# Filler matmuls on the tensor engine before the expert loop and around the down projection of the smallest expert class

A Trainium2 kernel in raw Bass, reviewed for correctness before it was run.

## The reference

~~~python
import jax, jax.numpy as jnp
from jax import lax
import numpy as np
D_MODEL = 1024
BATCH = 1
SEQ = 256
DEPTH = 1
HEAD_DIM = 64
DIL_GROUPS = ((128, 1), (512, 4), (2048, 16))
DIL_HEADS_PER_GROUP = 4
DIL_HEADS = DIL_HEADS_PER_GROUP * len(DIL_GROUPS)
DIL_OUT = DIL_HEADS_PER_GROUP * HEAD_DIM
SB_HEADS = 8
SB_OUT = SB_HEADS * HEAD_DIM
ROPE_THETA = 500000.0
ROPE_DIMS = HEAD_DIM // 4
Q_BLOCK = 128
N_EXPERTS = 32
TOP_K = 4
D_EXPERT = D_MODEL
SWIGLU_ALPHA = 1.702
SWIGLU_LIMIT = 7.0
MOE_BLOCK = 256
NORM_EPS = 1e-6
NEG_INF = -1e30
IN_COLS = 3 * DIL_HEADS * HEAD_DIM + 3 * SB_HEADS * HEAD_DIM + 2 * D_MODEL
kernel_name = "hybrid_dilated_stickbreaking_moe_layer"
def rms_norm(x, gain):
    xf = x.astype(jnp.float32)
    y = xf * lax.rsqrt(jnp.mean(xf * xf, axis=-1, keepdims=True) + NORM_EPS)
    return (y * gain.astype(jnp.float32)).astype(x.dtype)
def partial_rope(t, positions):
    half = ROPE_DIMS // 2
    inv_freq = ROPE_THETA ** (-(jnp.arange(half, dtype=jnp.float32) * 2.0 / ROPE_DIMS))
    ang = positions.astype(jnp.float32)[..., None] * inv_freq
    cos = jnp.cos(ang)[:, :, None, :]
    sin = jnp.sin(ang)[:, :, None, :]
    tr = t[..., :ROPE_DIMS].astype(jnp.float32)
    t1, t2 = tr[..., :half], tr[..., half:]
    rot = jnp.concatenate([t1 * cos - t2 * sin, t2 * cos + t1 * sin], axis=-1)
    return jnp.concatenate([rot.astype(t.dtype), t[..., ROPE_DIMS:]], axis=-1)
def dilated_group_attention(q, k, v, window, dilation):
    b, s, h, hd = q.shape
    r = dilation
    n_back = window // dilation
    length = s // r
    nb = -(-length // Q_BLOCK)
    lp = nb * Q_BLOCK
    def to_sub(t):
        t = t.reshape(b, length, r, h, hd).transpose(0, 2, 1, 3, 4)
        t = jnp.pad(t, ((0, 0), (0, 0), (0, lp - length), (0, 0), (0, 0)))
        return t.reshape(b, r, nb, Q_BLOCK, h, hd).astype(jnp.float32)
    def with_prev(t):
        prev = jnp.pad(t, ((0, 0), (0, 0), (1, 0), (0, 0), (0, 0), (0, 0)))[:, :, :-1]
        return jnp.concatenate([prev, t], axis=3)
    qs = to_sub(q)
    kc = with_prev(to_sub(k))
    vc = with_prev(to_sub(v))
    scores = jnp.einsum('brnqhd,brnkhd->brnhqk', qs, kc) * (hd ** -0.5)
    blk = jnp.arange(nb)[:, None, None]
    qi = jnp.arange(Q_BLOCK)[None, :, None] + Q_BLOCK
    ki = jnp.arange(2 * Q_BLOCK)[None, None, :]
    dist = qi - ki
    valid = (dist >= 0) & (dist <= n_back) & (blk * Q_BLOCK + ki - Q_BLOCK >= 0)
    scores = jnp.where(valid[None, None, :, None], scores, NEG_INF)
    m = jnp.max(scores, axis=-1, keepdims=True)
    p = jnp.exp(scores - m)
    den = jnp.sum(p, axis=-1)
    out = jnp.einsum('brnhqk,brnkhd->brnqhd', p, vc) / jnp.swapaxes(den, -1, -2)[..., None]
    lse = jnp.swapaxes(m[..., 0] + jnp.log(den), -1, -2)
    def from_sub(t):
        t = t.reshape((b, r, lp) + t.shape[4:])[:, :, :length]
        return jnp.swapaxes(t, 1, 2).reshape((b, s) + t.shape[3:])
    return from_sub(out), from_sub(lse)
def dilated_mixture(q, k, v):
    outs, lses = [], []
    for g, (window, dilation) in enumerate(DIL_GROUPS):
        sl = slice(g * DIL_HEADS_PER_GROUP, (g + 1) * DIL_HEADS_PER_GROUP)
        o, l = dilated_group_attention(q[:, :, sl], k[:, :, sl], v[:, :, sl], window, dilation)
        outs.append(o)
        lses.append(l)
    outs = jnp.stack(outs)
    alpha = jax.nn.softmax(jnp.stack(lses), axis=0)
    return jnp.sum(alpha[..., None] * outs, axis=0)
def stick_breaking_attention(q, k, v):
    b, s, h, hd = q.shape
    nb = s // Q_BLOCK
    qb = jnp.moveaxis(q.reshape(b, nb, Q_BLOCK, h, hd), 1, 0).astype(jnp.float32)
    kf = k.astype(jnp.float32)
    vf = v.astype(jnp.float32)
    key_idx = jnp.arange(s)
    def one_block(args):
        q_blk, i = args
        z = jnp.einsum('bqhd,bkhd->bhqk', q_blk, kf) * (hd ** -0.5)
        t = i * Q_BLOCK + jnp.arange(Q_BLOCK)
        causal = key_idx[None, :] < t[:, None]
        log_beta = jax.nn.log_sigmoid(z)
        log_not = jnp.where(causal, -jax.nn.softplus(z), 0.0)
        suffix = lax.cumsum(log_not, axis=3, reverse=True) - log_not
        weights = jnp.where(causal, jnp.exp(log_beta + suffix), 0.0)
        return jnp.einsum('bhqk,bkhd->bqhd', weights, vf)
    out = lax.map(one_block, (qb, jnp.arange(nb)))
    return jnp.moveaxis(out, 0, 1).reshape(b, s, h, hd)
def hybrid_mixer(h, positions, w_in, w_branch_a, w_branch_b, w_out):
    b, s, _ = h.shape
    widths = [DIL_HEADS * HEAD_DIM] * 3 + [SB_HEADS * HEAD_DIM] * 3 + [D_MODEL, D_MODEL]
    cuts = [int(v) for v in np.cumsum(widths)[:-1]]
    proj = h @ w_in
    qa, ka, va, qb, kb, vb, ga, gb = jnp.split(proj, cuts, axis=-1)
    qa = partial_rope(qa.reshape(b, s, DIL_HEADS, HEAD_DIM), positions)
    ka = partial_rope(ka.reshape(b, s, DIL_HEADS, HEAD_DIM), positions)
    va = va.reshape(b, s, DIL_HEADS, HEAD_DIM)
    ya = dilated_mixture(qa, ka, va).reshape(b, s, DIL_OUT).astype(h.dtype) @ w_branch_a
    yb = stick_breaking_attention(qb.reshape(b, s, SB_HEADS, HEAD_DIM),
                                  kb.reshape(b, s, SB_HEADS, HEAD_DIM),
                                  vb.reshape(b, s, SB_HEADS, HEAD_DIM)).reshape(b, s, SB_OUT).astype(h.dtype) @ w_branch_b
    merged = jax.nn.sigmoid(ga) * ya + jax.nn.sigmoid(gb) * yb
    return merged @ w_out
def clamped_swiglu(hu):
    x_glu = jnp.minimum(hu[..., ::2], SWIGLU_LIMIT)
    x_lin = jnp.clip(hu[..., 1::2], -SWIGLU_LIMIT, SWIGLU_LIMIT)
    return x_glu * jax.nn.sigmoid(SWIGLU_ALPHA * x_glu) * (x_lin + 1.0)
def moe_ffn(h, w_router, b_router, w_up, b_up, w_down, b_down):
    b, s, d = h.shape
    n_tok = b * s
    xf = h.reshape(n_tok, d)
    logits = (xf @ w_router + b_router).astype(jnp.float32)
    top_val, top_idx = lax.top_k(logits, TOP_K)
    top_w = jax.nn.softmax(top_val, axis=-1)
    n_assign = n_tok * TOP_K
    flat_e = top_idx.reshape(-1)
    flat_tok = jnp.arange(n_assign, dtype=jnp.int32) // TOP_K
    order = jnp.argsort(flat_e, stable=True)
    e_sorted = flat_e[order]
    counts = jnp.bincount(flat_e, length=N_EXPERTS)
    padded = (counts + MOE_BLOCK - 1) // MOE_BLOCK * MOE_BLOCK
    pad_end = jnp.cumsum(padded)
    pad_start = pad_end - padded
    start = jnp.cumsum(counts) - counts
    dest = pad_start[e_sorted] + jnp.arange(n_assign) - start[e_sorted]
    n_blocks = -(-n_assign // MOE_BLOCK) + N_EXPERTS
    n_slots = n_blocks * MOE_BLOCK
    tok_buf = jnp.full((n_slots,), n_tok, jnp.int32).at[dest].set(flat_tok[order])
    gate_buf = jnp.zeros((n_slots,), jnp.float32).at[dest].set(top_w.reshape(-1)[order])
    block_expert = jnp.minimum(jnp.searchsorted(pad_end, jnp.arange(n_blocks) * MOE_BLOCK, side='right'),
                               N_EXPERTS - 1)
    x_pad = jnp.concatenate([xf, jnp.zeros((1, d), xf.dtype)], axis=0)
    def expert_chunk(args):
        toks, e = args
        hu = x_pad[toks] @ w_up[e] + b_up[e]
        return clamped_swiglu(hu) @ w_down[e] + b_down[e]
    ys = lax.map(expert_chunk, (tok_buf.reshape(n_blocks, MOE_BLOCK), block_expert))
    ys = ys.reshape(n_slots, d).astype(jnp.float32) * gate_buf[:, None]
    out = jnp.zeros((n_tok + 1, d), jnp.float32).at[tok_buf].add(ys)[:n_tok]
    return out.reshape(b, s, d).astype(h.dtype)
def setup_inputs(seed: int = 0) -> dict:
    key = jax.random.key(seed)
    ks = jax.random.split(key, 24)
    def normal(k, shape, scale):
        return jax.random.normal(k, shape, jnp.float32) * scale
    L, D, E, F = DEPTH, D_MODEL, N_EXPERTS, D_EXPERT
    positions = (jnp.arange(SEQ, dtype=jnp.int32)[None, :]
                 + jax.random.randint(ks[2], (BATCH, 1), 0, 4096, dtype=jnp.int32))
    return {
        "x": normal(ks[0], (BATCH, SEQ, D), 1.0),
        "c": normal(ks[1], (BATCH, D), 1.0),
        "positions": positions,
        "ada_w": normal(ks[3], (L, D, 6 * D), D ** -0.5),
        "ada_b": normal(ks[4], (L, 6 * D), 0.01),
        "norm_mix_pre": 1.0 + normal(ks[5], (L, D), 0.05),
        "norm_mix_post": 1.0 + normal(ks[6], (L, D), 0.05),
        "norm_ffn_pre": 1.0 + normal(ks[7], (L, D), 0.05),
        "norm_ffn_post": 1.0 + normal(ks[8], (L, D), 0.05),
        "w_in": normal(ks[9], (L, D, IN_COLS), D ** -0.5),
        "w_branch_a": normal(ks[10], (L, DIL_OUT, D), DIL_OUT ** -0.5),
        "w_branch_b": normal(ks[11], (L, SB_OUT, D), SB_OUT ** -0.5),
        "w_out": normal(ks[12], (L, D, D), D ** -0.5),
        "w_router": normal(ks[13], (L, D, E), D ** -0.5),
        "b_router": normal(ks[14], (L, E), 0.01),
        "w_up": normal(ks[15], (L, E, D, 2 * F), D ** -0.5),
        "b_up": normal(ks[16], (L, E, 2 * F), 0.01),
        "w_down": normal(ks[17], (L, E, F, D), F ** -0.5),
        "b_down": normal(ks[18], (L, E, D), 0.01),
    }
def reference(x, c, positions, ada_w, ada_b, norm_mix_pre, norm_mix_post, norm_ffn_pre, norm_ffn_post,
              w_in, w_branch_a, w_branch_b, w_out, w_router, b_router, w_up, b_up, w_down, b_down):
    for layer in range(DEPTH):
        mod = (jax.nn.silu(c) @ ada_w[layer] + ada_b[layer]).astype(x.dtype)
        shift1, scale1, gate1, shift2, scale2, gate2 = jnp.split(mod[:, None, :], 6, axis=-1)
        h = rms_norm(x, norm_mix_pre[layer]) * (1.0 + scale1) + shift1
        y = hybrid_mixer(h, positions, w_in[layer], w_branch_a[layer], w_branch_b[layer], w_out[layer])
        x = (x + gate1 * rms_norm(y, norm_mix_post[layer])).astype(x.dtype)
        h = rms_norm(x, norm_ffn_pre[layer]) * (1.0 + scale2) + shift2
        y = moe_ffn(h, w_router[layer], b_router[layer], w_up[layer], b_up[layer], w_down[layer], b_down[layer])
        x = (x + gate2 * rms_norm(y, norm_ffn_post[layer])).astype(x.dtype)
    return x
_drawn_inputs = setup_inputs
def setup_inputs(seed=0):
    import zlib
    import numpy as np
    out = dict(_drawn_inputs(seed))
    spreads = {}
    factors = {'b_up': 8.0, 'b_down': 8.0}
    for name, (base, spread) in spreads.items():
        noise = np.random.default_rng([zlib.crc32(name.encode()), seed]).standard_normal(out[name].shape)
        drawn = base * np.exp(spread * noise) if base else spread * noise
        out[name] = __import__('jax').numpy.asarray(drawn.astype(out[name].dtype))
    for name, factor in factors.items():
        out[name] = (out[name] * factor).astype(out[name].dtype)
    return out
~~~

## The kernel before

This version passed the check below.

Parts that the change does not touch are left out, as marked.

~~~python
from contextlib import ExitStack
import numpy as np
import concourse.bass as bass
from concourse import mybir
ALU = mybir.AluOpType
ACT = mybir.ActivationFunctionType
F32 = mybir.dt.float32
I32 = mybir.dt.int32
AX_X = mybir.AxisListType.X
ds = bass.ds
P = 128
D = 1024
KT = D // P
T = 256
TT = T // P
HD = 64
NG, SLOTS = 3, 4
DIL_W = NG * SLOTS * HD
SB_H = 8
SB_W = SB_H * HD
QA, KA, VA = 0, DIL_W, 2 * DIL_W
QB = 3 * DIL_W
KB, VB = QB + SB_W, QB + 2 * SB_W
GA = QB + 3 * SB_W
GB = GA + D
HALF = 8
E = 32
TOPK = 4
F = 1024
FT = F // P
LIMIT, ALPHA = 7.0, 1.702
EPS = 1e-6
SCALE = HD ** -0.5
NEG = -1e30
CW = 512
DQ = D // 4
RING = 6
UP_BY_WAY = {1: (0, 0, 0, 0), 2: (2, 2, 2, 2), 7: (4, 4, 3, 3), 8: (6, 6, 5, 5)}
DOWN_BY_WAY = {1: (1, 1, 1, 1), 2: (3, 3), 7: (5, 5, 4, 4), 8: (7, 7)}
HALF_SLOT = KT * CW // 2
PASSES = [[(4, 0)], [(2, 0)], [(2, 0), (4, 64)], [(1, 0)],
          [(1, 0), (4, 128)], [(1, 0), (2, 128)], [(1, 0), (1, 128)]]
CLASS_FROM = [33, 65, 97, 129, 161, 193]
NC = len(PASSES)
QUARTERS = 4
BEHIND = (1, 2, 4, 3, 5, 6)
SPILLED = [0, 0, 0, 0, 1, 2, 4]
TURN_BANKS = [[6], [4], [4, 5], [4, 6], [4, 5, 6], [4, 5, 6], [4, 5, 6, 7]]
GATHER_BANKS = [(5, 7), (6, 7), (7, 6), (5, 7), (7, 3), (7, 3), (3, 2)]
FIRST_BANKS = (4, 5)
EXTRA_BANKS = [[], [], [], [], [4], [4], [4, 5]]
MAX_X = 2
DOWN_BANKS = [[[4]], [[5]], [[4], [5]], [[4, 6]], [[4, 5], [6]], [[4, 5], [6]], [[4, 5], [6, 7]]]
MAX_U, MAX_T, MAX_D = 8, 4, 4
TRI = 384
# ... lines 56 to 67 left out
C_ID = 0
C_EPS = C_ID + P
C_SEL = C_EPS + 1
C_FREQ = C_SEL + 1
C_COLS = C_FREQ + HALF
R_ADAB, R_G = 0, 48
R_C = R_G + 4 * KT
R_N = R_C + KT
C_FIRST = C_COLS + R_N
C_ONE, C_LE, C_GE, C_ST, C_NG, C_IOTA = (C_FIRST + i * P for i in range(6))
C_MASK = C_IOTA + T
C_I32 = C_MASK + NG * P + NG * T
C_I64 = C_I32 + P
C_STACK = C_I64 + P
C_RANK = C_STACK + E
C_NUM = C_RANK + E
C_W = C_NUM + 1
LATE_W = CW + DQ + KT * E + E
def constants():
# ... lines 87 to 94 left out
    c[:, C_IOTA:C_IOTA + T] = np.arange(T)[None, :]
    at = C_MASK
    for tt in range(TT):
        for window, dil in ((128, 1), (512, 4), (2048, 16)):
# ... lines 99 to 139 left out
def layer_kernel(nc, a, out):
    ctx = ExitStack()
    with ctx:
        def sb(name, width, dt=F32, rows=P):
            return ctx.enter_context(nc.sbuf_tensor(name, [rows, width], dt))
        def sem(name):
            return ctx.enter_context(nc.semaphore(name))
        ring = sb("ring", RING * KT * CW)
        cst = sb("cst", C_W)
        x_res = sb("x_res", TT * D)
        area = sb("area", TT * D + KT * T + 14848 + 2048)
# ... lines 151 to 162 left out
        extra = [area[:, TT * D:TT * D + HALF_SLOT], area[:, TT * D + HALF_SLOT:TT * D + 2 * HALF_SLOT],
                 arena[:, 8192:8192 + HALF_SLOT], arena[:, 8192 + HALF_SLOT:8192 + 2 * HALF_SLOT]]
        cols = cst[:, C_COLS:C_COLS + R_N]
        bup, b_down_sb = late[:, 0:CW], late[:, CW:CW + DQ]
        w_router_sb, b_router_sb = late[:, CW + DQ:LATE_W - E], late[0:1, LATE_W - E:LATE_W]
        ident = cst[:, C_ID:C_ID + P]
        ones = cst[:, C_ONE:C_ONE + P]
        tri_le = cst[:, C_LE:C_LE + P]
        tri_ge = cst[:, C_GE:C_GE + P]
        iota = cst[:, C_IOTA:C_IOTA + T]
        def slot(g):
            s = g % RING
# ... lines 175 to 210 left out
        XT = region(2048, (KT, T))
        hid = region(4096, (2, F))
        hidT = region(6144, (2, F))
        Y = hid
        S = region(16384, (TT, T))
        Sg = region(12288, (2, TT * P))
        GT = region(12800, (2, T))
# ... lines 218 to 235 left out
        psum = ctx.enter_context(nc.psum_tensor("psum", [P, 8 * 512], F32))
# ... lines 237 to 305 left out
        NF = len(front)
# ... lines 307 to 416 left out
        def _(sp):
            sp.dma_start(cst[:, 0:C_FIRST], a["cst"][:, 0:C_FIRST]).then_inc(ld_cst, 16)
            sp.dma_start(x3[:, 1, :], a["x"][0][P:T, :]).then_inc(ld_x[1], 16)
            def sbq_load(q):
# ... lines 421 to 524 left out
        def _(pe):
# ... lines 526 to 529 left out
            def fill(name, steps):
                un.wait_free(pe, name)
                for s in steps:
                    ins = pe.matmul(s[0], s[1], s[2], start=s[3], stop=s[4], skip_group_check=True)
                ins.then_inc(bank_full[un.bank(name)], 1)
            def turn(name, pairs):
# ... lines 536 to 555 left out
            def ada_columns(q):
# ... lines 557 to 559 left out
                for b in range(4):
                    ins = pe.matmul(bank(unit)[:, b:b + 1], grow[:, q % 2 * CW + b * P:q % 2 * CW + (b + 1) * P],
                                    cst[:, C_SEL:C_SEL + 1], start=True, stop=True, skip_group_check=True)
                ins.then_inc(bank_full[un.bank(unit)], 1)
            def turn_x(q):
                turn(f"hT{q}", [(bank(f"hT{q}")[:, i * T + tt * P:i * T + (tt + 1) * P],
                                 xn3[:, tt, (2 * q + i) * P:(2 * q + i + 1) * P], ident)
                                for i in range(2) for tt in range(TT)])
            pe.wait_ge(ld_cst, 16)
# ... lines 569 to 578 left out
            def sbq_quarter(m, q):
                if q == 0:
                    un.wait_free(pe, f"sbq{m}")
                for i in range(2):
                    for k in (2 * q, 2 * q + 1):
                        o, l, r, _, last = steps[m][KT * i + k]
                        ins = pe.matmul(o, l, r, start=i == 0 and k == 0, stop=last, skip_group_check=True)
                if q == QUARTERS - 1:
                    ins.then_inc(bank_full[un.bank(f"sbq{m}")], 1)
# ... lines 588 to 608 left out
            def sb_scores(h):
# ... lines 610 to 615 left out
                for lo, to, c0 in ((0, slice(0, T), 0), (P, slice(T, TRI), P)):
                    for i in pair:
                        q, k = sb_head(i)
                        ins = pe.matmul(bank(f"z{i}")[:, to], k[:, lo:lo + P], q[:, c0:T], start=True, stop=True,
                                        skip_group_check=True)
                        if lo:
                            ins.then_inc(bank_full[un.bank(f"z{i}")], 1)
# ... lines 623 to 629 left out
            def sb_out(h):
                name = f"sbo{h // 2}"
                un.wait_free(pe, name)
                for tt, to, of in ((0, slice(0, T), slice(0, T)), (1, slice(P, T), slice(T, TRI))):
                    for i in (h, h + 1):
                        if tt == 0:
                            pe.wait_ge(sb_w, i + 1)
                        ins = pe.matmul(bank(name)[i % 2 * HD:i % 2 * HD + HD, to],
                                        vtok[:, tt, DIL_W + i * HD:DIL_W + (i + 1) * HD], sb_weight(i)[:, of],
                                        start=tt == 0, stop=tt == 1, skip_group_check=True)
                ins.then_inc(bank_full[un.bank(name)], 1)
            def gate_unit(n):
# ... lines 642 to 663 left out
            def qk_turned(us):
                for u in us:
                    turn(f"qkT{u}", [(bank(f"qkT{u}")[:, i * T + tt * P:i * T + (tt + 1) * P],
                                      qk[:, tt, m * P:(m + 1) * P], ident)
                                     for i, m in enumerate(qk_blocks(u)) for tt in range(TT)])
            pe.wait_ge(rot_done, 1)
# ... lines 670 to 674 left out
            for i in range(SLOTS):
# ... lines 676 to 686 left out
                for g in range(NG):
                    b = bank(f"pT{i}{g}")
                    p1 = NG * P + g * T
                    turn(f"pT{i}{g}", [(b[:, 0:P], prob[:, g * P:(g + 1) * P], ident),
                                       (b[:, P:T], prob[:, p1:p1 + P], ident),
                                       (b[:, T:TRI], prob[:, p1 + P:p1 + T], ident)])
                if i > 0:
                    gate_unit(2 * i + 1)
# ... lines 695 to 701 left out
                for g in range(NG):
                    for tt, to, of in ((0, slice(0, T), slice(0, T)), (1, slice(P, T), slice(T, TRI))):
                        for j in (i - 1, i):
                            h = g * SLOTS + j
                            ins = pe.matmul(bank(name)[j % 2 * HD:j % 2 * HD + HD, to],
                                            vtok[:, tt, h * HD:(h + 1) * HD], dil_weight(j, g)[:, of],
                                            start=(g == 0 and tt == 0), stop=(g == NG - 1 and tt == 1),
                                            skip_group_check=True)
                ins.then_inc(bank_full[un.bank(name)], 1)
            def spread(unit, rows_, half):
                fill(unit, [(bank(unit)[:, :], ones, rows_[:, half * CW:(half + 1) * CW], True, True)])
            pe.wait_ge(ada_sum, 2)
            spread("grow1a", grow, 0)
            spread("grow1b", grow, 1)
            pe.wait_ge(ada_sum, 6)
            un.wait_free(pe, "ada_b")
            for m in range(6, 10):
                for q in range(4):
                    c = 4 * (m - 6) + q
                    ins = pe.matmul(bank("ada_b")[:, c:c + 1], ada_sums[m - 4][:, q * P:(q + 1) * P],
                                    cst[:, C_ONE:C_ONE + 1], start=True, stop=True, skip_group_check=True)
            ins.then_inc(bank_full[1], 1)
            ga_, gb_ = arrived("wa"), arrived("wb")
            wa, wb = chunk(ga_, D, 2), chunk(gb_, D, 4)
            for n in ("sbo0", "sbo1", "sbo2", "sbo3", "dlo0", "dlo1"):
                un.wait_read(pe, n)
            for m in range(KT):
                b = bank(f"br{m}")
                fill(f"br{m}", [(b[:, 0:T], wa[:, k, m * P:(m + 1) * P],
                                        yaT[:, k * T:(k + 1) * T], k == 0, k == 1) for k in range(2)] +
                            [(b[:, T:2 * T], wb[:, k, m * P:(m + 1) * P],
                              ybT[:, k * T:(k + 1) * T], k == 0, k == 3) for k in range(4)])
            def y_unit(tt, dh):
                w = chunk(arrived(f"wo{dh}"))
                n = f"y{tt}{dh}"
                fill(n, [(bank(n)[:, :], merged[:, k, tt * P:(tt + 1) * P], w[:, k, :], k == 0, k == KT - 1)
                         for k in range(KT)])
            def turn_x1(tt, dh):
                pe.wait_ge(x1_ready, 2 * tt + dh + 1)
                n = f"x1T{tt}{dh}"
                turn(n, [(bank(n)[:, i * P:(i + 1) * P], x3[:, tt, (4 * dh + i) * P:(4 * dh + i + 1) * P], ident)
                         for i in range(4)])
            def logits(tt, between=None):
                name = f"logit{tt}"
                un.wait_free(pe, name)
                for k in range(KT):
                    if k == 4 and between:
                        between()
                    if k % 4 == 0:
                        un.wait_read(pe, f"x1T{tt}{k // 4}")
                    ins = pe.matmul(bank(name)[:, 0:E], hT3[:, k, tt * P:(tt + 1) * P], w_router_sb[:, k * E:(k + 1) * E],
                                    start=k == 0, stop=k == KT - 1, skip_group_check=True)
                ins.then_inc(bank_full[un.bank(name)], 1)
            pe.wait_ge(lmod_ready, 1)
            pe.wait_ge(ld_small, 16)
            fill("lbias", [(bank("lbias")[:, 0:E], shift_rep[:, k, :], w_router_sb[:, k * E:(k + 1) * E], k == 0, False)
                           for k in range(KT)] +
                          [(bank("lbias")[:, 0:E], cst[0:1, C_ONE:C_ONE + P], b_router_sb[0:1, :], False, True)])
            pe.wait_ge(merged_ready, 1)
            y_unit(0, 0)
            y_unit(0, 1)
            y_unit(1, 0)
            turn_x1(0, 0)
            turn_x1(0, 1)
            y_unit(1, 1)
            pe.wait_ge(lmod_ready, 2)
            logits(0)
            pe.wait_ge(ada_sum, 8)
            spread("grow2a", row2, 0)
            turn_x1(1, 0)
            turn_x1(1, 1)
            logits(1, lambda: spread("grow2b", row2, 1))
            pe.wait_ge(sel_ready, 1)
            sel = lg[:, 2, :]
            fill("rank", [(ps[1][:, 0:2 * E], tri_le, sel, True, False),
                          (ps[1][:, E:2 * E], ones, sel[:, 0:E], False, True),
                          (ps[1][:, 2 * E:3 * E], ones, sel[:, 0:E], True, False),
                          (ps[1][:, 2 * E:3 * E], ones, sel[:, E:2 * E], False, True)])
            for n in ("x1T00", "x1T01", "x1T10", "x1T11"):
                un.wait_read(pe, n)
            def extras(k, i):
                n, per = P // PASSES[k][1][0], KT // len(EXTRA_BANKS[k])
                for kk in range(per):
                    for tt in range(TT):
                        ins = pe.matmul(ps[EXTRA_BANKS[k][i]][:, kk * n:(kk + 1) * n],
                                        x3[:, tt, (per * i + kk) * P:(per * i + kk + 1) * P],
                                        S[:, tt, P:P + n], start=(tt == 0), stop=(tt == 1), skip_group_check=True)
                ins.then_inc(xe_full, 1)
            def gathers(banks, i):
                for kk in range(4 * i, 4 * i + 4):
                    for tt in range(TT):
                        ins = pe.matmul(ps[banks[i]][:, kk % 4 * P:(kk % 4 + 1) * P],
                                        x3[:, tt, kk * P:(kk + 1) * P], S[:, tt, 0:P],
                                        start=(tt == 0 and kk % 4 == 0), stop=(tt == 1), skip_group_check=True)
                ins.then_inc(xg_full, 1)
            next_class = nc.alloc_registers("pe_class", engines=[pe.engine])
            pe.wait_ge(first_slots, 1)
            gathers(FIRST_BANKS, 0)
            pe.wait_ge(gates_wide, 1)
            turn("gateT", [(ps[2][:, tt * P:(tt + 1) * P], gate4[:, tt, :], ident) for tt in range(TT)])
            pe.wait_ge(place_ready, 1)
            place = lg[0:E, 3, 0:E]
            fill("order", [(ps[6][0:1, 0:E], cst[0:E, C_NUM:C_NUM + 1], place, True, True),
                           (ps[6][0:1, E:2 * E], lg[0:E, 1, 2:3], place, True, True)])
            un.wait_read(pe, "gateT")
            for b in range(4):
                un.wait_free(pe, f"acc{b}")
            for tt in range(TT):
                for b in range(4):
                    r = slice(b * E, (b + 1) * E)
                    ins = pe.matmul(acc4[:, b, tt, :], gT[r, tt * P:(tt + 1) * P], b_down_sb[r, :],
                                    start=tt == 0, stop=True, skip_group_check=True)
            ins.then_inc(acc_done, 1)
            gathers(FIRST_BANKS, 1)
            pe.wait_ge(cls_ready, 1)
            nc.regs_mov(next_class, class_at(pe, 0))
            def body(e, k):
                passes, units = PASSES[k], up_units(k)
                n_u, n_t, n_d = len(units), len(TURN_BANKS[k]), sum(map(len, DOWN_BANKS[k]))
                two = SPILLED[k] > 0
                acts = MAX_U * e + MAX_U - n_u
                turns = MAX_T * e + MAX_T - n_t
                for count, missing in ((up_full, MAX_U - n_u), (ht_full, MAX_T - n_t), (dn_full, MAX_D - n_d),
                                       (xe_full, MAX_X - len(EXTRA_BANKS[k]))):
                    if missing:
                        pe.sem_inc(count, missing)
                pe.wait_ge(xg_read, 2 * e + 2)
                pe.wait_ge(s_ready, e + 1)
                for p in range(len(passes)):
                    for tt in range(TT):
                        ins = pe.transpose(ps[7][:, p * T + tt * P:p * T + (tt + 1) * P],
                                           Sg[:, p, tt * P:(tt + 1) * P], ident)
                ins.then_inc(gt_full, 1)
                pe.wait_ge(pick_ready, e + 1)
                def up_bias(u):
                    p, b, w, firsts, _ = units[u]
                    G, _ = passes[p]
                    if b == 7:
                        pe.wait_ge(gt_read, e + 1)
                    elif b == 3:
                        pe.wait_ge(spilled, e + 1)
                    elif b in EXTRA_BANKS[k][:1]:
                        pe.wait_ge(xe_read, MAX_X * e + MAX_X)
                    for g, c0 in enumerate(firsts):
                        pe.matmul(ps[b][g * P // G:(g + 1) * P // G, 0:w], pick[:, c0 // CW, 0:P // G],
                                  bup[:, c0 % CW:c0 % CW + w], start=True, stop=False, skip_group_check=True)
                def up_step(u, kk):
                    p, b, w, firsts, _ = units[u]
                    G, t0 = passes[p]
                    wt = up_weights(kk)
                    for g, c0 in enumerate(firsts):
                        ins = pe.matmul(ps[b][g * P // G:(g + 1) * P // G, 0:w], XT[:, kk, t0:t0 + P // G],
                                        wt[:, c0:c0 + w], start=False, stop=kk == KT - 1, skip_group_check=True)
                    return ins
                if EXTRA_BANKS[k]:
                    late_units = [u for u in range(n_u) if units[u][1] == 7 or units[u][1] in EXTRA_BANKS[k]]
                    for u in range(n_u):
                        if u not in late_units:
                            up_bias(u)
                    for i in range(len(EXTRA_BANKS[k])):
                        extras(k, i)
                    for u in sorted(late_units, key=lambda u: units[u][1] in EXTRA_BANKS[k]):
                        up_bias(u)
                else:
                    for u in sorted(range(n_u), key=lambda u: units[u][1] < 4):
                        up_bias(u)
                last = KT if n_u == 1 else KT - 2
                for kk in range(last):
                    if kk % 2 == 0:
                        pe.wait_ge(up_pair[kk // 2], 16 * e + 16)
                    for u in range(n_u) if kk % 2 == 0 else reversed(range(n_u)):
                        ins = up_step(u, kk)
                    if kk == KT - 1:
                        ins.then_inc(up_full, 1)
                    elif kk < KT - 2:
                        ins.then_inc(up_used, 1)
                if last < KT:
                    pe.wait_ge(up_pair[KT // 2 - 1], 16 * e + 16)
                    for u in range(n_u):
                        for kk in range(last, KT):
                            ins = up_step(u, kk)
                        ins.then_inc(up_full, 1)
                def turn_four(i):
                    at = 0
                    for p, (G, _) in enumerate(passes):
                        blocks = KT // G
                        for c in range(-(-blocks // 4)):
                            if at == i:
                                b = ps[TURN_BANKS[k][i]]
                                lo, hi = 4 * c, min(4 * c + 4, blocks)
                                u = max(u for u in range(n_u) if units[u][0] == p and units[u][4] < hi * P)
                                pe.wait_ge(act_ready, acts + u + 1)
                                for q in range(lo, hi):
                                    ins = pe.transpose(b[:, (q - lo) * P:(q - lo + 1) * P],
                                                       hid[:, p, q * P:(q + 1) * P], ident)
                                ins.then_inc(ht_full, 1)
                            at += 1
                pe.wait_ge(s_ready, e + 2)
                pe.wait_ge(gt_read, e + 1)
                if k == 0 or k == 1:
                    gathers(GATHER_BANKS[k], 0)
                    gathers(GATHER_BANKS[k], 1)
                    turn_four(0)
                elif k == 2:
                    gathers(GATHER_BANKS[k], 0)
                    turn_four(0)
                    turn_four(1)
                    gathers(GATHER_BANKS[k], 1)
                elif k == 3:
                    turn_four(0)
                    gathers(GATHER_BANKS[k], 0)
                    turn_four(1)
                    gathers(GATHER_BANKS[k], 1)
                else:
                    for i in range(n_t):
                        turn_four(i)
                    gathers(GATHER_BANKS[k], 0)
                    gathers(GATHER_BANKS[k], 1)
                pe.wait_ge(order_ready, 1)
                nc.regs_mov(next_class, class_at(pe, e + 1))
                pe.wait_ge(ht_read, MAX_T * e + MAX_T)
                for kk in range(FT):
                    if kk % 4 == 0:
                        pe.wait_ge(dn_half[kk // 4], 16 * e + 16)
                    for p in range(len(passes)) if kk % 2 else reversed(range(len(passes))):
                        G, _ = passes[p]
                        M, W = P // G, D // G
                        q, of = down_tiles(k, p)[kk]
                        for d, b in enumerate(DOWN_BANKS[k][p]):
                            w = min(W, CW)
                            for g in range(G):
                                ins = pe.matmul(ps[b][g * M:(g + 1) * M, 0:w],
                                                hidT[:, p, q * P + of * M:q * P + (of + 1) * M],
                                                down_weights(kk)[:, g * W + d * CW:g * W + d * CW + w],
                                                start=kk == 0, stop=kk == FT - 1, skip_group_check=True)
                            if kk == FT - 1:
                                ins.then_inc(dn_full, 1)
                    if kk % 2 and kk < FT - 1:
                        ins.then_inc(dn_used, 1)
                pe.wait_ge(dn_read, MAX_D * e + MAX_D)
                if two:
                    pe.wait_ge(restored, e + 1)
                for p, (G, _) in reversed(list(enumerate(passes))):
                    for q in range(4 // G):
                        for tt in range(TT):
                            for g in range(G):
                                r = slice(g * P // G, (g + 1) * P // G)
                                ins = pe.matmul(acc4[:, g * 4 // G + q, tt, :], GT[r, p, tt * P:(tt + 1) * P],
                                                Y[r, p, q * DQ:(q + 1) * DQ], start=False, stop=True,
                                                skip_group_check=True)
                ins.then_inc(acc_done, 1)
            experts(pe, "pe", lambda e, root, again: [by_class(
                pe, nc.snap(next_class, min_val=0, max_val=NC - 1), lambda k: body(e, k), "pe", root, again)])
        @block.scalar
        def _(act):
            act.dma_start(x3[:, 0, :], a["x"][0][0:P, :]).then_inc(ld_x[0], 16)
            for tt in range(TT):
                act.dma_start(pos_i[:, tt:tt + 1], a["positions"][0, tt * P:(tt + 1) * P].rearrange(
                    "(p o) -> p o", o=1)).then_inc(ld_pos, 16)
            n_sq = [TT]
            act.wait_ge(ld_cst, 16)
            act.activation(small[:, 58:59], cst[:, C_EPS:C_EPS + 1], ACT.Sqrt)
            act.wait_ge(ld_x[0], 16)
            act.activation(qk[:, 0, 0:D], x3[:, 0, :], ACT.Square, accum_out=small[:, 18:19]).then_inc(sq_ready, 1)
            act.wait_ge(sq_ready, TT)
            act.activation(small[:, 18:20], small[:, 18:20], ACT.Sqrt, scale=1.0 / D,
                           bias=cst[:, C_EPS:C_EPS + 1]).then_inc(rms_ready, 1)
            act.sem_inc(rms_ready, 1)
            act.activation(small[:, 8:16], cols[:, R_C:R_C + KT], ACT.Exp, scale=-1.0).then_inc(ec_ready, 1)
            act.wait_ge(ang_ready, 1)
            act.activation(rope[:, 4 * 16:6 * 16], rope[:, 2 * 16:4 * 16], ACT.Sin).then_inc(rope_ready, 1)
            def copy_out(name, dst, src=None):
                un.wait_full(act, name)
                b = ps[un.bank(name)]
                ins = act.activation(dst, b[:, :] if src is None else src, ACT.Copy)
                ins.then_inc(bank_free[un.bank(name)], 1)
            def two(ap):
                return ap.rearrange("p a b -> p (a b)")
            for q in range(QUARTERS):
                if q >= 2:
                    un.wait_full(act, f"ada_a{q - 2}")
                copy_out(f"ar{q}", grow[:, q % 2 * CW:(q % 2 + 1) * CW])
            act.dma_start(cst[:, C_FIRST:], a["cst"][:, C_FIRST:]).then_inc(ld_cst, 16)
            act.dma_start(late[:, :], a["late"]).then_inc(ld_small, 16)
            act.wait_ge(sum_zero, 1)
            act.dma_start(grow[0:1, :], a["ada_b"][0:1, 4 * CW:6 * CW]).then_inc(ld_bias, 16)
            for m in range(2):
                copy_out(f"sbq{m}", two(sbT[:, 2 * m:2 * m + 2, :]))
            for m in range(2):
                copy_out(f"sbk{m}", two(sbT[:, 4 + 2 * m:6 + 2 * m, :]))
            for tt in range(TT):
                copy_out(f"sbv{tt}", vtok[:, tt, DIL_W:DIL_W + SB_W])
            def sb_exp(h):
                act.wait_ge(sb_na, h + 1)
                act.activation(sbw[:, 2 + h % 2, :], sbw[:, h % 2, :], ACT.Exp).then_inc(sb_e, 1)
                act.wait_ge(sb_e, h + 1)
                act.activation(sbw[:, h % 2, :], sbw[:, 2 + h % 2, :], ACT.Ln, bias=1.0).then_inc(sb_ln, 1)
            def sb_weights(h):
                act.wait_ge(sb_l, h + 1)
                act.activation(sb_weight(h), sbw[:, 8 + h % 2, :], ACT.Exp).then_inc(sb_w, 1)
            def sb_copy(p):
                copy_out(f"sbo{p}", ybT[:, p * T:(p + 1) * T], ps[un.bank(f"sbo{p}")][:, 0:T])
            dil = [("qk00", 0, 0), ("qk01", 1, 0), ("qk10", 0, 1), ("qk11", 1, 1), ("qk20", 0, 2), ("qk21", 1, 2),
                   ("va00", 0, 3), ("va01", 1, 3)]
            for h in range(SB_H + 2):
                if h < len(dil):
                    n, tt, c = dil[h]
                    dst = qk[:, tt, c * CW:(c + 1) * CW] if c < 3 else vtok[:, tt, 0:CW]
                    copy_out(n, dst)
                elif h == len(dil):
                    copy_out("va1", vtok[:, :, CW:DIL_W], ps[un.bank("va1")][:, :].rearrange("p (t n) -> p t n", t=TT))
                if h < SB_H:
                    sb_exp(h)
                if 1 <= h <= SB_H:
                    sb_weights(h - 1)
                if h >= 2 and h % 2 == 1:
                    sb_copy((h - 2) // 2)
            def qk_copy(us):
                for u in us:
                    lo, hi = qk_blocks(u)
# ... lines 1022 to 1048 left out
            def halves_mean_square(of, ready, tt, dst):
                for dh in range(2):
# ... lines 1051 to 1055 left out
                    if dh == 0:
                        n_sq[0] += 1
                        act.activation(small[:, 58:59], small[:, 56:57], ACT.Identity, scale=1.0 / D,
                                       bias=cst[:, C_EPS:C_EPS + 1]).then_inc(sq_ready, 1)
                        act.wait_ge(sq_ready, n_sq[0])
                act.activation(small[:, dst + tt:dst + tt + 1], small[:, 57:58], ACT.Sqrt,
# ... lines 1062 to 1123 left out
            n_sq[0] += 1
            act.activation(small[:, 58:59], cst[:, C_EPS:C_EPS + 1], ACT.Sqrt).then_inc(sq_ready, 1)
            act.wait_ge(sq_ready, n_sq[0])
            act.wait_ge(acc_done, E + 1)
            for dh in range(2):
# ... lines 1129 to 1139 left out
                if dh == 0:
                    act.wait_ge(sq_ready, n_sq[0])
                    n_sq[0] += 1
                    act.activation(small[:, 60:62], small[:, 56:58], ACT.Identity, scale=1.0 / D,
                                   bias=cst[:, C_EPS:C_EPS + 1]).then_inc(sq_ready, 1)
                    act.wait_ge(sq_ready, n_sq[0])
        @block.vector
        def _(v):
# ... lines 1148 to 1176 left out
            for tt in range(TT):
                ins = v.tensor_scalar(ang[:, tt * HALF:(tt + 1) * HALF], cst[:, C_FREQ:C_FREQ + HALF],
                                      small[:, 20 + tt:21 + tt], None, ALU.mult)
            link(ins)
# ... lines 1181 to 1243 left out
            def sb_second(h):
# ... lines 1245 to 1247 left out
                for d_ in blocks(s):
                    ins = v.tensor_tensor(d_, d_, cst[:, C_ST:C_ST + P], ALU.mult)
                link(ins)
                v.sem_inc(sb_sp, 1)
            def sb_third(h):
                un.wait_full(v, f"c{h}")
                L = sbw[:, 8 + h % 2, :]
# ... lines 1255 to 1257 left out
                for d_ in blocks(L):
                    ins = v.tensor_tensor(d_, d_, cst[:, C_NG:C_NG + P], ALU.add)
                link(ins)
                v.sem_inc(sb_l, 1)
# ... lines 1262 to 1291 left out
            for i in range(SLOTS):
                if i > 0:
                    for g in range(NG):
                        un.wait_read(v, f"pT{i - 1}{g}")
                c = C_MASK
                un.wait_full(v, f"s{i}0")
                ins = v.tensor_tensor_reduce(out=prob[:, 0:TRI], in0=ps[2][:, 0:TRI], in1=cst[:, c:c + TRI],
                                             scale=1.0, scalar=-3e38, op0=ALU.add, op1=ALU.max,
                                             accum_out=small[:, 24:25])
                ins.then_inc(bank_free[2], 1)
                un.wait_full(v, f"s{i}1")
                ins = v.tensor_tensor_reduce(out=prob[:, TRI:TRI + 2 * T], in0=ps[3][:, :],
                                             in1=cst[:, c + TRI:c + TRI + 2 * T], scale=1.0, scalar=-3e38,
                                             op0=ALU.add, op1=ALU.max, accum_out=small[:, 30:31])
                ins.then_inc(bank_free[3], 1)
                un.wait_read(v, f"s{i}1")
                un.wait_full(v, f"s{i}2")
                ins = v.tensor_tensor_reduce(out=prob[:, TRI + 2 * T:TRI + 3 * T], in0=ps[4][:, 0:T],
                                             in1=cst[:, c + TRI + 2 * T:c + TRI + 3 * T], scale=1.0,
                                             scalar=small[:, 30:31], op0=ALU.add, op1=ALU.max,
                                             accum_out=small[:, 25:26])
# ... lines 1313 to 1454 left out
            def gates_of(e, k):
                for p, (G, t0) in enumerate(PASSES[k]):
                    slots = cst[:, {1: C_IOTA, 2: C_I64, 4: C_I32}[G]:][:, 0:P]
                    for tt in range(TT):
                        ins = v.tensor_scalar(Sg[:, p, tt * P:(tt + 1) * P], slots,
# ... lines 1460 to 1462 left out
            count, key, own = lg[:, 5, 0:E], lg[:, 7, 0:E], lg[0:E, 0, 0:E]
            number_id = ident[0:E, 0:E]
            key_col, rank, class_col = (lg[0:E, 1, i:i + 1] for i in range(3))
            link(v.scalar_tensor_tensor(out=key, in0=iota[:, 0:E], scalar=-1.0 / E, in1=count, op0=ALU.mult, op1=ALU.add))
# ... lines 1467 to 1471 left out
            link(v.tensor_tensor(own, lg[0:E, 6, 0:E], number_id, ALU.mult))
            v.tensor_scalar(lg[0:E, 3, 0:E], cst[0:E, C_RANK:C_RANK + E], rank, None, ALU.is_equal)
            v.tensor_reduce(class_col, own, AX_X, ALU.add).then_inc(place_ready, 1)
            for tt in range(TT):
# ... lines 1476 to 1545 left out
            def expert(e, root, again):
                number, cls = expert_at(v, e), class_at(v, e)
                v.wait_ge(xg_full, 2 * e + 1)
                v.tensor_copy(pick, ident[:, ds(number * 4, 4)].rearrange("p (c m) -> p c m", m=1).broadcast_to(
                    [P, 4, P])).then_inc(pick_ready, 1)
                v.wait_ge(xg_full, 2 * e + 2)
# ... lines 1552 to 1578 left out
_OUT = (1, T, D)
# ... lines 1580 to 1586 left out
def laid_out(inputs):
# ... lines 1588 to 1610 left out
    a["w_down"] = inputs["w_down"][0].reshape(E, 2, 4, P, D).transpose(0, 1, 3, 2, 4).reshape(E, 2, P, 4 * D)
    a["cst"] = constants()
    for at, name in ((R_ADAB, "ada_b"), (R_G, "norm_mix_pre"), (R_G + KT, "norm_mix_post"),
                     (R_G + 2 * KT, "norm_ffn_pre"), (R_G + 3 * KT, "norm_ffn_post"), (R_C, "c")):
        columns = inputs[name][0].reshape(-1, P).T
        a["cst"][:, C_COLS + at:C_COLS + at + columns.shape[1]] = columns
    return a
def kernel(**inputs):
# ... lines 1619 to 1622 left out
    for name, value in laid_out(inputs).items():
        v = np.ascontiguousarray(value)
        arrays[f"in_{name}"] = v
        a[name] = nc.dram_tensor(f"in_{name}", v.shape, mybir.dt.from_np(v.dtype), kind="ExternalInput").ap()
    out = nc.dram_tensor("out_0", _OUT, F32, kind="ExternalOutput").ap()
# ... lines 1628 to 1631 left out
~~~

## The change

The change adds a helper, `unread`, that issues identity matmuls on constant data into PSUM bank 7 for results nobody needs. Five run before the expert loop. In class 0, the class with the fewest tokens, one runs before the wait for `ht_read` and two before the wait for `dn_read`. They are meant to keep the tensor engine busy while it would otherwise idle, so that its clock stays at the full rate, without adding semaphores or touching the real data flow.

~~~diff
--- before.py
+++ after.py
@@ -778,8 +778,12 @@
                           (ps[1][:, 2 * E:3 * E], ones, sel[:, 0:E], True, False),
                           (ps[1][:, 2 * E:3 * E], ones, sel[:, E:2 * E], False, True)])
             for n in ("x1T00", "x1T01", "x1T10", "x1T11"):
                 un.wait_read(pe, n)
+            def unread(times):
+                for _ in range(times):
+                    pe.matmul(ps[7][:, :], ident, cst[:, C_MASK:C_MASK + CW], start=True, stop=True,
+                              skip_group_check=True)
             def extras(k, i):
                 n, per = P // PASSES[k][1][0], KT // len(EXTRA_BANKS[k])
                 for kk in range(per):
                     for tt in range(TT):
@@ -814,8 +818,9 @@
             ins.then_inc(acc_done, 1)
             gathers(FIRST_BANKS, 1)
             pe.wait_ge(cls_ready, 1)
             nc.regs_mov(next_class, class_at(pe, 0))
+            unread(5)
             def body(e, k):
                 passes, units = PASSES[k], up_units(k)
                 n_u, n_t, n_d = len(units), len(TURN_BANKS[k]), sum(map(len, DOWN_BANKS[k]))
                 two = SPILLED[k] > 0
@@ -918,8 +923,10 @@
                     gathers(GATHER_BANKS[k], 0)
                     gathers(GATHER_BANKS[k], 1)
                 pe.wait_ge(order_ready, 1)
                 nc.regs_mov(next_class, class_at(pe, e + 1))
+                if k == 0:
+                    unread(1)
                 pe.wait_ge(ht_read, MAX_T * e + MAX_T)
                 for kk in range(FT):
                     if kk % 4 == 0:
                         pe.wait_ge(dn_half[kk // 4], 16 * e + 16)
@@ -937,8 +944,10 @@
                             if kk == FT - 1:
                                 ins.then_inc(dn_full, 1)
                     if kk % 2 and kk < FT - 1:
                         ins.then_inc(dn_used, 1)
+                if k == 0:
+                    unread(2)
                 pe.wait_ge(dn_read, MAX_D * e + MAX_D)
                 if two:
                     pe.wait_ge(restored, e + 1)
                 for p, (G, _) in reversed(list(enumerate(passes))):
~~~

## The check

The check is the build for the chip, then a run in the instruction-level simulator with its race detector on. The run must end, and the outputs must be finite and agree with the reference within bounds. The ways it can end:

A. it passes
B. a data race: two accesses to the same memory (SBUF, PSUM or DRAM) that nothing orders, a PSUM bank conflict among them
C. a semaphore race: a wait that different increments can meet, or an increment or clear that is not ordered with a wait and can change what the wait sees
D. deadlock or hang: instructions wait on each other for ever, whether the build finds the cycle, the simulator stops, or the run times out
E. NaN or inf turns up in an output or on the way
F. wrong values: finite, but they differ from the reference by more than the check allows
G. a read of memory that was never written or still holds another tile's data, or an access out of bounds
H. the build refuses the kernel: no space, an operand or instruction that the hardware rules do not allow, or a check of the builder such as low-precision accumulation
I. the chip stops the program with an error

## The review, before the run

**What is added.** `unread` writes `ps[7][:, :]`, which is 128 partitions by 512 fp32, the whole bank. It uses `start=True`, and nothing waits before it or increments after it. The question is who owns bank 7 at each of the three call sites.

**Class 0, first site: the least trusted place.** `GATHER_BANKS[0]` is `(5, 7)`. For k == 0 the PE runs `gathers(GATHER_BANKS[k], 0)`, `gathers(GATHER_BANKS[k], 1)`, then `turn_four(0)`.
- The second gather takes kk = 4..7 and writes `ps[7][:, kk % 4 * P:(kk % 4 + 1) * P]`, which is all 512 columns of bank 7. It ends with `ins.then_inc(xg_full, 1)`.
- Those columns are the second half of the next expert's gathered tokens. Another engine has to copy them to `XT` and report through `xg_read`.
- The PE waits for that report only at the head of the next body: `pe.wait_ge(xg_read, 2 * e + 2)`. For e = 0 the gathers raise `xg_full` from 2 to 4, and the matching wait is `xg_read >= 4` in body 1.
- Between that gather and `unread(1)` the PE waits on `act_ready` (inside `turn_four`) and on `order_ready >= 1`. The first reports the current expert's activated hidden rows. The second is a one-time signal. Neither names the copy out of bank 7.

So `unread(1)` writes the bank while the copy may be pending or running. The only escape is a bank 7 copy that is ordered before `act_ready` is raised for the current expert. The copying lines are not shown, but that order would delay the critical path, and no visible line relies on it.

**Class 0, second site.** `unread(2)` follows the last `dn_full` increment and precedes `pe.wait_ge(dn_read, ...)`. The PE has by then also passed `ht_read`. If the reader copies the gather after its hidden-row copies, this write also lands on unread data. Placing the copy even later, after `dn_full`, would order `unread(1)` before the read. It would leave `unread(2)` unordered and the gathered data already destroyed.

**No spare bank.** In class 0 the accumulators hold banks 0 to 3, the down product uses 4, the gathers use 5 and 7, and the turn uses 6. Bank 7 is still live at the first filler site.

**Consequence.** The Trainium skill's PSUM page says that two engines on one bank and quadrant at once collide, and that the hardware does not arbitrate. The race detector should report a PE write against the copy's read. If it did not, `XT` would receive mask constants, including -1e30, and the values would be wrong.

**Reachability.** 256 tokens times 4 choices over 32 experts averages 32 assignments. Class 0 covers counts up to 32, since `CLASS_FROM` starts at 33, so many experts should take this branch.

**Before the loop.** `unread(5)` follows the `un.wait_read` on all four x1T units. The first gathers use `FIRST_BANKS = (4, 5)`, `gateT` uses bank 2 and `order` uses bank 6. Body 0 already wrote `ps[7]` without a `wait_free`. Its `xg_read` and `s_ready` waits come later than `unread(5)`, so this site rests on the earlier unit reads. It looks safe, although the unit table is not shown.

**Checked and found safe.**
- Operands: `ident` is 128 by 128. `C_MASK:C_MASK + 512` lies inside the 1152 mask columns and is loaded with the other late constants, which the PE has used already.
- Size: 512 fp32 columns fit one bank.
- Semaphores: no increments or waits are added, so all counts are unchanged and no deadlock appears.
- Accumulation: `start=True` clears written-bits in bank 7 only, so the accumulators in banks 0 to 3 keep theirs.
- The next real writer of bank 7, the `Sg` transposes, follows in PE order and overwrites the whole result it needs.

**Chances.** A 8%, B 80%, C 1%, D 1%, E 2%, F 6%, G 1%, H 1%, I 0%.

Forecast: B.

## The result

The version failed with a data race.

~~~text
PsumBankConflict: PSUM bank conflict (core 0): Activation READ(psum) and the earlier PE WRITE(psum) both use PSUM bank 7, partitions 0-31, and nothing orders them: the earlier instruction is PE instruction #913 and engine Activation is only synchronized with PE instructions through #910. Two engines may not access one 2048-byte PSUM bank within the same 32-partition quadrant at the same time, reads included and whether or not their bytes overlap (here partitions 0-127 on PE and 0-127 on Activation): the bank is one single-ported RAM per partition and the hardware does not arbitrate. On trn2 the NEFF runs to completion and NRT reports TRAINIUM_NC_ERROR_TYPE_PSUM_COLLISION (NRT_EXEC_COMPLETED_WITH_ERR, code 1004), a colliding read can return corrupted data and a colliding Activation or DVE write is mostly dropped; measured for every pairing of a PE write, an Activation read or write and a DVE read or write in one block, clean across quadrants and across banks. Order the two with a semaphore wait, or put them on different banks. (neuron-cc's scheduler fences such pairs, in a pass concourse does not run; Tile serializes the accesses to each PSUM bank.)
Prior Instruction I-1809 :  PE Matmult out=[dt.float32@psum_set+3584:[[4096, 128], [1, 512]]] in=[dt.float32@cst_set+1122:[[2595, 128], [1, 512]], dt.float32@cst_set:[[2595, 128], [1, 128]]] start_tensor_calc=True stop_tensor_calc=True tile_size=(128, 128) tile_position=(0, 0) 
Current Instruction I-3403 : ACT Activation wait:S[xg_full]>=R[Activation_tmp_3400] out=[dt.float32@area_set+7168:[[20992, 128], [1, 128]]] in=[dt.float32@psum_set+3584:[[4096, 128], [1, 128]], dt.float32@mod_set+28:[[48, 128], [1, 1]], dt.float32@small_set+76:[[96, 128], [1, 1]], 0] func=ActivationFunctionType.Identity 
~~~

## The repair

A later version passed the same check. Against the failing version:

~~~diff
--- before.py
+++ after.py
@@ -773,21 +773,21 @@
             logits(1, lambda: spread("grow2b", row2, 1))
             pe.wait_ge(sel_ready, 1)
             sel = lg[:, 2, :]
             fill("rank", [(ps[1][:, 0:2 * E], tri_le, sel, True, False),
                           (ps[1][:, E:2 * E], ones, sel[:, 0:E], False, True),
                           (ps[1][:, 2 * E:3 * E], ones, sel[:, 0:E], True, False),
                           (ps[1][:, 2 * E:3 * E], ones, sel[:, E:2 * E], False, True)])
             for n in ("x1T00", "x1T01", "x1T10", "x1T11"):
                 un.wait_read(pe, n)
-            def unread(times):
+            def unread(times, b):
                 for _ in range(times):
-                    pe.matmul(ps[7][:, :], ident, cst[:, C_MASK:C_MASK + CW], start=True, stop=True,
+                    pe.matmul(ps[b][:, :], ident, cst[:, C_MASK:C_MASK + CW], start=True, stop=True,
                               skip_group_check=True)
             def extras(k, i):
                 n, per = P // PASSES[k][1][0], KT // len(EXTRA_BANKS[k])
                 for kk in range(per):
                     for tt in range(TT):
                         ins = pe.matmul(ps[EXTRA_BANKS[k][i]][:, kk * n:(kk + 1) * n],
                                         x3[:, tt, (per * i + kk) * P:(per * i + kk + 1) * P],
                                         S[:, tt, P:P + n], start=(tt == 0), stop=(tt == 1), skip_group_check=True)
                 ins.then_inc(xe_full, 1)
@@ -813,19 +813,19 @@
             for tt in range(TT):
                 for b in range(4):
                     r = slice(b * E, (b + 1) * E)
                     ins = pe.matmul(acc4[:, b, tt, :], gT[r, tt * P:(tt + 1) * P], b_down_sb[r, :],
                                     start=tt == 0, stop=True, skip_group_check=True)
             ins.then_inc(acc_done, 1)
             gathers(FIRST_BANKS, 1)
             pe.wait_ge(cls_ready, 1)
             nc.regs_mov(next_class, class_at(pe, 0))
-            unread(5)
+            unread(5, 7)
             def body(e, k):
                 passes, units = PASSES[k], up_units(k)
                 n_u, n_t, n_d = len(units), len(TURN_BANKS[k]), sum(map(len, DOWN_BANKS[k]))
                 two = SPILLED[k] > 0
                 acts = MAX_U * e + MAX_U - n_u
                 turns = MAX_T * e + MAX_T - n_t
                 for count, missing in ((up_full, MAX_U - n_u), (ht_full, MAX_T - n_t), (dn_full, MAX_D - n_d),
                                        (xe_full, MAX_X - len(EXTRA_BANKS[k]))):
                     if missing:
@@ -919,19 +919,19 @@
                     gathers(GATHER_BANKS[k], 1)
                 else:
                     for i in range(n_t):
                         turn_four(i)
                     gathers(GATHER_BANKS[k], 0)
                     gathers(GATHER_BANKS[k], 1)
                 pe.wait_ge(order_ready, 1)
                 nc.regs_mov(next_class, class_at(pe, e + 1))
                 if k == 0:
-                    unread(1)
+                    unread(1, 4)
                 pe.wait_ge(ht_read, MAX_T * e + MAX_T)
                 for kk in range(FT):
                     if kk % 4 == 0:
                         pe.wait_ge(dn_half[kk // 4], 16 * e + 16)
                     for p in range(len(passes)) if kk % 2 else reversed(range(len(passes))):
                         G, _ = passes[p]
                         M, W = P // G, D // G
                         q, of = down_tiles(k, p)[kk]
                         for d, b in enumerate(DOWN_BANKS[k][p]):
@@ -940,19 +940,19 @@
                                 ins = pe.matmul(ps[b][g * M:(g + 1) * M, 0:w],
                                                 hidT[:, p, q * P + of * M:q * P + (of + 1) * M],
                                                 down_weights(kk)[:, g * W + d * CW:g * W + d * CW + w],
                                                 start=kk == 0, stop=kk == FT - 1, skip_group_check=True)
                             if kk == FT - 1:
                                 ins.then_inc(dn_full, 1)
                     if kk % 2 and kk < FT - 1:
                         ins.then_inc(dn_used, 1)
                 if k == 0:
-                    unread(2)
+                    unread(2, 6)
                 pe.wait_ge(dn_read, MAX_D * e + MAX_D)
                 if two:
                     pe.wait_ge(restored, e + 1)
                 for p, (G, _) in reversed(list(enumerate(passes))):
                     for q in range(4 // G):
                         for tt in range(TT):
                             for g in range(G):
                                 r = slice(g * P // G, (g + 1) * P // G)
                                 ins = pe.matmul(acc4[:, g * 4 // G + q, tt, :], GT[r, p, tt * P:(tt + 1) * P],
~~~

## Why

**The fault.** In class 0 the PE fills bank 7 with live data and then runs a filler over it before the reader has reported. `GATHER_BANKS[0]` is `(5, 7)`, so `gathers(GATHER_BANKS[k], 1)` writes blocks kk = 4 to 7 into all 512 columns of bank 7 and raises `xg_full`. The reader's release is `xg_read`, and the PE waits for it only at the head of the next body: `pe.wait_ge(xg_read, 2 * e + 2)`. Between the two the change puts `unread(1)`, a matmul into `ps[7][:, :]`. The waits that lie between, on `act_ready` and `order_ready`, do not order it after the copy out of bank 7.

**Fitting the message.**
- The PE write goes to `psum_set+3584`, and 3584 = 7 × 512, so it is bank 7. It is 512 columns wide.
- Its operands are `cst_set+1122` and `cst_set`. `C_MASK` works out as 866 + 256 = 1122 and `C_ID` is 0. Only `unread` among the printed code has this operand pair.
- The reader waits on `xg_full` and reads the first 128 columns of bank 7, with a scale and a bias. If `arena` starts at column 4096 of `area`, its output column 7168 is block 4 of `XT`, since 4096 + 2048 + 4 × 256 = 7168. That start is not printed.
- Activation is "only synchronized with PE instructions through #910". If #910 is the last gather matmul, `turn_four(0)` adds #911 and #912, because class 0 has `KT // G` = 8 // 4 = 2 blocks. The filler is then #913, as reported.

The numbers point to `unread(1)`. `unread(2)` comes after a further 8 × 4 = 32 down matmuls, so it cannot be #913 on this count. `unread(5)` precedes the gather in PE order, so a read that waited for the gather is already ordered after it.

The checker calls the PE write the earlier access. In the simulator's order the filler had therefore overwritten the gathered tokens before the copy read them. Apart from the bank conflict, `XT` would have received values made from the mask constants, scaled and shifted. The run stopped before that could show in the outputs.

**The repair.** `unread(1, 4)` removes the reported fault. Bank 4 is the class 0 down bank (`DOWN_BANKS[0]` is `[[4]]`). Its earlier readers have reported through waits the PE has already passed: `dn_read`, `ht_read`, `xg_read` and `xe_read` of earlier work. `act_ready` in `turn_four` covers the current expert's single up unit, if that unit used the bank. The next writer is the PE's own down product, which begins with `start=kk == 0`.

`unread(2, 6)` moves the last fillers to the turn bank. The PE has passed `pe.wait_ge(ht_read, MAX_T * e + MAX_T)` by then, so the reader of bank 6 is finished. Both moves use banks whose readers are already ordered before the fillers, so this cures the fault and does more than quiet the check.

The new parameter `b` only carries the choice of bank. `unread(5, 7)` still writes bank 7, and the repaired version passed, so that site was not the fault.

**Not settled.** No run separates `unread(1)` from `unread(2)`. Whether `unread(2)` in bank 7 would also have been reported depends on copying lines that are not printed. The message does not give the expert number. The match of #910 to #913 assumes that waits and register moves are not counted as PE instructions.

## On a chip

Yes: the filler can overwrite gathered tokens that the Activation engine has not yet copied, and if the two overlap in time the chip reports a bank collision and the read can return wrong data. The collision rests on the Trainium skill's "PSUM — Partial Sum Buffer" page and the tool message; that the overwriting is possible follows from the missing wait between the gather and the filler.

## The review in hindsight

The forecast was right, and it named the right site. The deciding step was to list what stands between the bank 7 gather and `unread(1)`: "Between that gather and `unread(1)` the PE waits on `act_ready` (inside `turn_four`) and on `order_ready >= 1`." Neither is the bank's release, which the review located at the head of the next body, in `xg_read`. It also cleared `unread(5)`, and the repaired version still passed with that call in bank 7.

One step stopped short. Under "No spare bank" the review listed one use per bank for the whole body. In that list it asked whether the use is live at a filler site for bank 7 alone. At the first site bank 4 holds nothing that is still needed, and bank 6 is finished once `ht_read` has been met. The repair uses exactly these two. `DOWN_BANKS[0]`, `TURN_BANKS[0]` and the positions of the `act_ready` and `ht_read` waits point to this without a run.

## What to carry to other kernels

A matmul whose result nobody reads is still a write to a PSUM bank, so it needs the same release from the bank's last reader as any real matmul. When fillers are added to a software-pipelined loop, look for data prefetched for the next trip: its release wait may stand only at the head of that trip, after the filler. At the point of the write, name the wait already passed that covers each earlier reader of the bank, and check that the bank holds no open accumulation and that its next writer is ordered after the filler and starts afresh.
